# A change to a kernel

A Trainium2 kernel in Tile for eight cores. Each change is traced through the code before it is run; then its result is given, and at the end why.

## The inputs

From the reference program:

~~~python
D_MODEL = 1024
BATCH = 1
SEQ = 1024
DEPTH = 2
CHUNK = 64
N_A_LAYERS = DEPTH // 2
N_B_LAYERS = DEPTH - N_A_LAYERS
HEAD_DIM = 64
MEM_TOKENS = 256
MEM_HEADS = 4
MEM_WIDTH = MEM_HEADS * HEAD_DIM
MIX_WIDTH = D_MODEL
LRU_WIDTH = MIX_WIDTH - MEM_WIDTH
RG_BLOCKS = 8
RG_BLOCK_WIDTH = LRU_WIDTH // RG_BLOCKS
CONV_WIDTH = 4
RG_C = 8.0
SWA_HEADS = LRU_WIDTH // HEAD_DIM
SWA_KV_HEADS = 4
SWA_GROUP = SWA_HEADS // SWA_KV_HEADS
SWA_Q_WIDTH = SWA_HEADS * HEAD_DIM
SWA_KV_WIDTH = SWA_KV_HEADS * HEAD_DIM
WINDOW = 128
WINDOW_CHUNKS = WINDOW // CHUNK
BAND = WINDOW_CHUNKS * CHUNK
D_FF = 4 * D_MODEL
N_BUCKETS = 32
MAX_DISTANCE = 128
EPS = 1e-6
NEG_INF = -1e30
kernel_name = 'yoco_rglru_swa_sink_hybrid'
~~~

The reference program's inputs, by name, type and shape, before any split over the cores:

~~~text
x: bfloat16 [1, 1024, 1024]
mem: bfloat16 [1, 256, 1024]
mem_norm_g: bfloat16 [1024]
mix_norm_g: bfloat16 [2, 1024]
mlp_norm_g: bfloat16 [2, 1024]
w_mem_kv: bfloat16 [2, 1024, 512]
w_out: bfloat16 [2, 1024, 1024]
w1: bfloat16 [2, 1024, 4096]
w2: bfloat16 [2, 4096, 1024]
a_w_in: bfloat16 [1, 1024, 1792]
a_conv_w: bfloat16 [1, 4, 768]
a_conv_b: bfloat16 [1, 768]
a_gx_w: bfloat16 [1, 8, 96, 96]
a_gx_b: bfloat16 [1, 768]
a_ga_w: bfloat16 [1, 8, 96, 96]
a_ga_b: bfloat16 [1, 768]
a_lambda: bfloat16 [1, 768]
kv_norm_g: bfloat16 [1024]
w_kv_shared: bfloat16 [1024, 512]
b_w_in: bfloat16 [1, 1024, 1024]
b_sinks: bfloat16 [1, 12]
rel_bias: bfloat16 [32, 12]
final_norm_g: bfloat16 [1024]
~~~

## The kernel

This version passes the check below. Parts that the changes do not touch are left out, as marked.

~~~python
import numpy as np
from concourse import mybir, bass
from concourse.libnrt import PhysicalAddress, get_dma_mask_from_physical, logical_to_physical_core_id
from concourse.masks import make_identity
BF = mybir.dt.bfloat16
F16 = mybir.dt.float16
F32 = mybir.dt.float32
AF = mybir.ActivationFunctionType
ALU = mybir.AluOpType
AX = mybir.AxisListType
ENG = mybir.EngineType
D = 1024
EPS = 1e-6
FI = 256.0
def input_shard_spec():
    return {
        "w1": (None, None, "hbm"),
        "w2": (None, "hbm", None),
        "w_mem_kv": ("core_a", None, ("core_b", "hbm")),
    }
def _buckets(rel):
    n = -rel
    half = 16
    ret = (n < 0).astype(np.int32) * half
    n = np.abs(n)
    large = 8 + (np.log(np.maximum(n, 1) / 8) / np.log(128 / 8) * 8).astype(np.int32)
    large = np.minimum(large, half - 1)
    return ret + np.where(n < 8, n, large)
def _phys(arm, r):
    lg = arm.logical
    return logical_to_physical_core_id(lg - lg % 8 + r, arm.node_id_4, trn_type="TRN2")
def _mask(arm, a, b):
    return get_dma_mask_from_physical(_phys(arm, a), _phys(arm, b))
def _send(cc, arm, dst, src, sem, target):
    pr = _phys(arm, target)
    pa = PhysicalAddress.from_phys(pr)
    m = get_dma_mask_from_physical(arm.pa.phys, pr)
    cc.remote_dma(dst, src, remote_sem=sem, pid=pa.pnc, routing_id=pa.rid, dma_engine_mask=m)
def _inc(arm, a, b):
    return bin(_mask(arm, a, b)).count("1")
def kernel(tc, ins, outs):
    nc = tc.nc
    V, S, T, G, SP = nc.vector, nc.scalar, nc.tensor, nc.gpsimd, nc.sync
# ... lines 44 to 50 left out
    bk = _buckets(np.arange(191) - 127)
# ... lines 52 to 54 left out
    fd = nc.dram_tensor("fbias", [12, 192], BF)
    gath = nc.dram_tensor("gath", [8, 128, 1024], BF)
    with tc.sbuf_pool(name="c", bufs=1) as cp, tc.sbuf_pool(name="w", bufs=1) as wp, \
         tc.sbuf_pool(name="b", bufs=6) as bp, tc.sbuf_pool(name="m", bufs=1) as mp, \
         tc.psum_pool(name="ps", bufs=4) as pp, tc.psum_pool(name="acc", bufs=4) as ap_:
        def ps(shape, dt=F32):
            return pp.tile(shape, dt, name="ps", tag="ps")
        def acc(shape=(128, 4, 128)):
            return [ap_.tile(list(shape), F32, name="acc", tag="acc") for _ in range(2)]
        def big(shape, dt=F32, name="big"):
            return bp.tile(shape, dt, name=name, tag="big")
        ident = cp.tile([128, 128], F16, name="ident")
        identb = cp.tile([128, 128], BF, name="identb")
        identS = cp.tile([128, 128], F16, name="identS")
        onesb = cp.tile([128, 128], BF, name="onesb")
        jm = cp.tile([128, 128], BF, name="jm")
        swp = cp.tile([128, 128], F16, name="swp")
        dumm = cp.tile([1, 8], F32, name="dumm")
        kvs = cp.tile([128, 256], F16, name="kvs")
        kvg = cp.tile([128, 8, 256], F16, name="kvg")
        pk = cp.tile([128, 12], F32, name="pk")
        pkg = cp.tile([128, 8, 12], F32, name="pkg")
        hown = cp.tile([128, 9, 128], F16, name="hown")
        hoth = cp.tile([128, 9, 128], F16, name="hoth")
        psend = cp.tile([128, 1024], F16, name="psend")
        precv = cp.tile([128, 1024], F16, name="precv")
        ksend = cp.tile([128, 2, 64], F16, name="ksend")
        kh = cp.tile([128, 2, 64], F16, name="kh")
        vown = cp.tile([128, 256], F16, name="vown")
        vb0 = cp.tile([128, 256], F16, name="vb0")
        xown = cp.tile([128, 1024], BF, name="xown", tag="xown")
        xhal = big([3, 1024], BF, name="xhal")
        mt = cp.tile([128, 16], F32, name="mt")
        gr16 = cp.tile([16, 128], BF, name="gr16")
        gr = cp.tile([32, 128], BF, name="gr")
        cw30 = cp.tile([30, 128], BF, name="cw30")
        xrT = cp.tile([128, 6, 131], F16, name="xrT", tag="xrT")
        xcT = cp.tile([128, 6, 128], F16, name="xcT")
        dg = cp.tile([128, 6, 4, 128], BF, name="dg", tag="dg")
        gw = cp.tile([128, 2, 3, 2, 384], BF, name="gw", tag="gw")
        brow = cp.tile([6, 3, 128], BF, name="brow")
        bsel = cp.tile([6, 6, 128], BF, name="bsel")
        onesf = cp.tile([128, 128], F32, name="onesf")
        dgr = mp.tile([128, 128], F32, name="dgr", tag="KT")
        dgh = mp.tile([3, 4], F32, name="dgh")
        st0 = mp.tile([128, 2], F32, name="st0")
        memt = big([128, 2, 1024], BF, name="memt")
        rb = cp.tile([32, 12], BF, name="rb")
        skb = cp.tile([128, 12], BF, name="skb")
        ohf = cp.tile([32, 192], F32, name="ohf")
        ohs = cp.tile([32, 192], BF, name="ohs")
        fsb = cp.tile([12, 192], BF, name="fsb")
        wm = wp.tile([128, 8, 128], BF, name="wm")
        win = wp.tile([128, 8, 1792], BF, name="win", tag="win")
        wo = wp.tile([128, 8, 1024], BF, name="wo", tag="wo")
        gT = cp.tile([128, 48], F32, name="gT")
        gmix0, gmix1, gmem, gmlp0, gmlp1, gkv = (gT[:, 8 * i:8 * i + 8] for i in range(6))
        cwT = cp.tile([128, 30], F32, name="cwT")
        AA = cp.tile([128, 6, 9], F32, name="AA")
        HH = cp.tile([128, 6, 9], F32, name="HH")
        zz = cp.tile([128, 128], F32, name="zz")
        cs = cp.tile([128, 6], F32, name="cs")
        sk8 = cp.tile([128, 12], F32, name="sk8")
        g1 = cp.tile([128, 16], F32, name="g1")
        aw = ins["a_w_in"][0].rearrange("(k p) c -> p k c", p=128)
        def table(func):
            S.activation(dumm[:, 4:5], dumm[:, 0:1], func)
        hist = []
        def sync_dep(inst, on, why):
            tc.add_manual_dep(inst.ins, on.ins.name, mybir.DependencyInfo(mybir.DependencyClass.Sync, mybir.DependencyReason.DATA), reason=why)
        def wdma(out, in_, depth=3, after=None):
            i = SP.dma_start(out=out, in_=in_)
            if len(hist) >= depth:
                sync_dep(i, hist[-depth], "bounded prefetch")
            if after is not None:
                sync_dep(i, after, "prefetch window")
            hist.append(i)
            return i
        def load_w1(l, qs, first=None):
            out = []
            for q in qs:
                t = wp.tile([128, 8, 512], BF, name="w1", tag=f"w1{q}")
                src = ins["w1"][l].rearrange("(k p) c -> p k c", p=128)
                for h in range(2):
                    wdma(t[:, :, h * 256:h * 256 + 256], src[:, :, q * 512 + h * 256:q * 512 + h * 256 + 256], after=first)
                    first = None
                out.append(t)
            return out
        def load_w2(l):
            out = []
            for q in range(4):
                t = wp.tile([128, 4, 1024], BF, name="w2", tag=f"w2{q}")
                for h in range(2):
                    r0_ = q * 512 + h * 256
                    wdma(t[:, 2 * h:2 * h + 2, :], ins["w2"][l, r0_:r0_ + 256, :].rearrange("(k p) c -> p k c", p=128))
                out.append(t)
            return out
        def transp(xn, idn, dt):
            t = ps([128, 8, 128], dt)
            for k in range(8):
                T.transpose(t[:, k, :], xn[:, k * 128:(k + 1) * 128], idn[:])
            return t
        def evac_g(dst, src, g, k0=0, n=8, dve=5):
            w = src.shape[2]
            V.tensor_tensor(dst[:, k0:k0 + dve, :], src[:, 0:dve, :], g[:, k0:k0 + dve].unsqueeze(2).to_broadcast([128, dve, w]), ALU.mult)
            for i in range(dve, n):
                S.activation(dst[:, k0 + i, :], src[:, i, :], AF.Copy, scale=g[:, k0 + i:k0 + i + 1])
        def evac_T(dst, A, g):
            for i in range(2):
                evac_g(dst, A[i], g, 4 * i, 4, 4)
        def rstd_bcast(sq, w, tag):
            t = ps([128, w])
            for k in range(8):
                T.matmul(t[:], lhsT=onesb[:], rhs=sq[:, k, :], start=(k == 0), stop=(k == 7))
            r = mp.tile([128, w], F32, name="rb_", tag=tag)
            S.activation(r[:], t[:], AF.Sqrt, scale=1.0 / D, bias=EPS)
            V.reciprocal(r[:], r[:])
            return r
        with tc.manual_schedule(), tc.collective(
# ... lines 174 to 185 left out
            def load_gate(j, wn, sel):
                src = ins[wn][0].rearrange("(g m) h k -> m h g k", g=2)
                for m, i, p0, p1, h0 in [((0, 0, 0, 96, 0), (1, 0, 96, 128, 0), (1, 1, 0, 64, 32), (2, 1, 64, 128, 0), (2, 2, 0, 32, 64), (3, 2, 32, 128, 0))[e] for e in sel]:
                    SP.dma_start(out=gw[p0:p1, j, i, :, 96 * m:96 * m + 96], in_=src[m, h0:h0 + p1 - p0, :, :])
            def load_bias(j, bn):
                SP.dma_start(out=brow[:, j, :], in_=ins[bn][0].rearrange("(n c) -> n c", c=128))
# ... lines 192 to 201 left out
            SP.dma_start(out=gr[24:32, :], in_=ins["kv_norm_g"].rearrange("(k p) -> k p", p=128))
            SP.dma_start(out=wm[:], in_=ins["w_mem_kv"][0].rearrange("(k p) c -> p k c", p=128))
            SP.dma_start(out=win[:, :, 1536:1792], in_=aw[:, :, 1536:1792])
            wdma(win[:, :, 0:384], aw[:, :, 0:384])
            wdma(win[:, :, 384:768], aw[:, :, 384:768])
            SP.dma_start(out=rb[:], in_=ins["rel_bias"][:, :])
            SP.dma_start(out=skb[:], in_=ins["b_sinks"][0:1, :].to_broadcast([128, 12]))
            SP.dma_start(out=ohf[:], in_=oh_d[:, :])
            def load_wo(h, **kw):
                wdma(wo[:, 2 * h:2 * h + 2, :], ins["w_out"][0, 256 * h:256 * h + 256, :].rearrange("(k p) c -> p k c", p=128), depth=2, **kw)
# ... lines 212 to 220 left out
            wps = ap_.tile([128, 512], F32, name="acc", tag="acc")
            def warm(n):
                for _ in range(n):
                    T.matmul(wps[:, 0:128], lhsT=identb[:], rhs=identb[:], start=True, stop=True)
# ... lines 225 to 234 left out
            hT0 = cp.tile([128, 8, 131], F16, name="hT0", tag="hT0")
# ... lines 236 to 253 left out
            def xr_bank(b0):
                t = ps([128, 3, 131])
                for kk in (range(4), range(4, 8)):
                    for i in range(3):
                        c = 768 + (b0 + i) * 128
                        for k in kk:
                            T.matmul(t[:, i, :], lhsT=win[:, k, c:c + 128], rhs=hT0[:, k, :], start=(k == 0 and i == 0), stop=(k == 7), skip_group_check=True)
                return t
# ... lines 262 to 265 left out
            r0 = mp.tile([128, 131], F32, name="r0", tag="KS")
# ... lines 267 to 271 left out
            h0n = mp.tile([128, 8, 128], F16, name="h0n", tag="h0n")
# ... lines 273 to 279 left out
            dgm = mp.tile([128, 2, 128], F16, name="dgm", tag="vm")
            ssm_ = mp.tile([128, 2], F32, name="ssm_")
# ... lines 282 to 285 left out
            H = [slice(0, 3), slice(3, 6)]
# ... lines 287 to 296 left out
            tx = mp.tile([128, 6, 128], F16, name="tx", tag="tx")
# ... lines 298 to 300 left out
            e2 = mp.tile([128, 6, 128], F16, name="e2", tag="e2")
            b = mp.tile([128, 6, 128], F16, name="b", tag="bb")
            hl = mp.tile([128, 6, 128], F16, name="hl", tag="hl")
            ac = mp.tile([128, 6, 128], F16, name="ac", tag="ac")
            gl = mp.tile([128, 6, 128], F16, name="gl", tag="gl")
            yh = mp.tile([128, 6, 128], F16, name="yh", tag="yh")
            ya = mp.tile([128, 6, 128], F16, name="ya", tag="ya")
            yc = mp.tile([128, 6, 128], F16, name="yc", tag="yc")
            def gates(j, hf):
                tg = ps([128, 3, 128])
                T.matmul(tg[:], lhsT=brow[:, 1 + j, :], rhs=bsel[:, H[hf], :], start=True, stop=False, skip_group_check=True)
                for o in range(3):
                    src = (0, 1) if o == 0 else (0, 1, 2) if o == 1 else (1, 2)
                    for i in src:
                        T.matmul(tg[:, o, :], lhsT=gw[:, j, i, hf, o * 128:o * 128 + 128], rhs=xcT[:, 3 * hf + i, :], start=False, stop=(i == src[-1]), skip_group_check=True)
                return tg
            zs = mp.tile([128, 6], F32, name="zs")
            tg0 = [gates(0, hf) for hf in range(2)]
            wmg = mp.tile([128, 8, 128], F16, name="wmg", tag="yc")
            tm = {}
            for i in range(2):
                for q in range(2):
                    t = tm[i, q] = ap_.tile([128, 4, 128], F32, name="acc", tag="acc")
                    for k in range(4):
                        T.matmul(t[:, k, :], lhsT=memt[:, i, (4 * q + k) * 128:(4 * q + k) * 128 + 128], rhs=dgm[:, i, :], start=True, stop=True, skip_group_check=True)
            for hf in range(2):
                sl = H[hf]
                S.activation(z[:, sl, :], tg0[hf][:], AF.Tanh, scale=0.5)
                V.scalar_tensor_tensor(z[:, sl, :], z[:, sl, :], 1.0, cs[:, sl].unsqueeze(2).to_broadcast([128, 3, 128]), ALU.add, ALU.mult)
            tg1 = [gates(1, hf) for hf in range(2)]
            t = ap_.tile([128, 32], BF, name="acc", tag="acc")
            T.transpose(t[:], gr[:], identb[0:32, 0:32])
            for hf in range(2):
                sl = H[hf]
                S.activation(v[:, sl, :], z[:, sl, :], AF.Tanh)
                S.activation(e2[:, sl, :], z[:, sl, :], AF.Exp, scale=2.0)
# ... lines 337 to 339 left out
            for i, q in ((0, 0), (0, 1), (1, 0), (1, 1)):
                V.tensor_copy(mnT[:, 4 * q:4 * q + 4, i * 128:(i + 1) * 128], tm[i, q][:])
# ... lines 342 to 344 left out
                if (i, q) == (0, 0):
                    V.tensor_copy(gT[:, 16:48], t[:])
                    G.tensor_tensor(wmg[:], wm[:], gmem.unsqueeze(2).to_broadcast([128, 8, 128]), ALU.mult)
            for hf in range(2):
                sl = H[hf]
                V.scalar_tensor_tensor(tx[:, sl, :], tx[:, sl, :], 1.0, xcT[:, sl, :], ALU.add, ALU.mult)
            V.tensor_reduce(zs[:], z[:], axis=AX.X, op=ALU.add)
# ... lines 352 to 356 left out
            tkv = ap_.tile([128, 256], F32, name="acc", tag="acc")
# ... lines 358 to 360 left out
            table(AF.Exp)
            inc1 = cc.remote_dma_broadcast_einops(kvg[:], kvs[:], remote_sem=s_kv, repeat="R p f -> S p R f")
            for hf in range(2):
# ... lines 364 to 374 left out
            qm = mp.tile([128, 2, 128], F16, name="qm", tag="qm")
            t = ps([128, 2, 128])
            for c in range(2):
                for k in range(8):
                    T.matmul(t[:, c, :], lhsT=win[:, k, 1536 + c * 128:1664 + c * 128], rhs=h0n[:, k, :], start=(k == 0), stop=(k == 7))
            S.copy(qm[:], t[:])
# ... lines 381 to 388 left out
            cc.wait_inc(s_kv, inc1, acquire=[kvg[:]])
# ... lines 390 to 395 left out
            def mem_values(l):
                vm = mp.tile([128, 2, 2, 128], F16, name="vm", tag="vm")
                t = ps([128, 2, 2, 128], F16)
                for i in range(2):
                    for c in range(2):
                        T.transpose(t[:, i, c, :], kvg[:, 4 * l + 2 + c, i * 128:(i + 1) * 128], ident[:])
                S.copy(vm[:], t[:])
                return vm
            def mem_scores(l, qm):
                sb = [ap_.tile([128, 2, 256], F32, name="acc", tag="acc") for _ in range(2)]
                for h in range(4):
                    o = 64 * (h % 2)
                    T.matmul(sb[h % 2][:, h // 2, :], lhsT=qm[o:o + 64, h // 2, :], rhs=kvg[o:o + 64, 4 * l + h // 2, :], start=True, stop=True)
                return sb
            def mem_soft(sb):
                mx = mp.tile([128, 2, 2], F32, name="mx", tag="mx")
                sm = mp.tile([128, 2, 2], F32, name="sm", tag="sm")
                pe = mp.tile([128, 4, 256], F16, name="pe", tag="h0n")
                for o in range(2):
                    V.tensor_reduce(mx[:, o, :], sb[o][:], axis=AX.X, op=ALU.max)
                    V.tensor_scalar(mx[:, o, :], mx[:, o, :], -0.125, None, ALU.mult)
                    for c in range(2):
                        h = 2 * c + o
                        S.activation(pe[:, h, :], sb[o][:, c, :], AF.Exp, scale=0.125, bias=mx[:, o, c:c + 1], accum_out=sm[:, o, c:c + 1])
                return pe, sm
            def mem_norm(pe, sm):
                for o in range(2):
                    V.reciprocal(sm[:, o, :], sm[:, o, :])
                    for c in range(2):
                        (G if o else V).tensor_scalar(pe[:, 2 * c + o, :], pe[:, 2 * c + o, :], sm[:, o, c:c + 1], None, ALU.mult)
            def mem_out(pe, vm, pool=None):
                pT = mp.tile([128, 4, 2, 128], F16, name="pT", tag="sq" if pool else "bb")
                for o in range(2):
                    t = pool.tile([128, 2, 2, 128], F16, name="acc", tag="acc") if pool else ps([128, 2, 2, 128], F16)
                    for c in range(2):
                        for i in range(2):
                            T.transpose(t[:, c, i, :], pe[:, 2 * c + o, i * 128:(i + 1) * 128], ident[:])
                    if o == 0:
                        S.copy(pT[:, 0:2], t[:])
                    else:
                        V.tensor_copy(pT[:, 2:4], t[:])
                ymT = mp.tile([128, 2, 128], F16, name="ymT", tag="ymT")
                t = ps([128, 2, 128])
                for q, h in enumerate((0, 2, 1, 3)):
                    o = 64 * (h % 2)
                    for i in range(2):
                        T.matmul(t[o:o + 64, h // 2, :], lhsT=vm[:, i, h // 2, o:o + 64], rhs=pT[:, q, i, :], start=(i == 0), stop=(i == 1), skip_group_check=True)
                S.copy(ymT[:], t[:])
                return ymT
            sb = mem_scores(0, qm)
            pe, sm = mem_soft(sb)
            table(AF.Gelu_apprx_tanh)
            for n in range(6):
                V.tensor_tensor_scan(ac[:, n, :], a[:, n, :], zz[:], 1.0, ALU.mult, ALU.add)
# ... lines 450 to 455 left out
            mem_norm(pe, sm)
            for hf in range(2):
                S.activation(gl[:, H[hf], :], tgt[hf][:], AF.Gelu_apprx_tanh)
# ... lines 459 to 462 left out
            A = acc()
            for d in range(8):
                T.matmul(A[d // 4][:, d % 4, :], lhsT=xown[:, d * 128:d * 128 + 128], rhs=identb[:], start=(d % 4 == 0), stop=False, skip_group_check=True)
            def w_out0(n, rhs, ds, stop=False):
                for d in ds:
                    T.matmul(A[d // 4][:, d % 4, :], lhsT=wo[:, n, d * 128:d * 128 + 128], rhs=rhs, start=False, stop=stop, skip_group_check=True)
            ymT = mem_out(pe, vm)
            table(AF.Sqrt)
            for n in range(3):
                w_out0(n, yh[:, n, :], range(8))
            for c in range(2):
                w_out0(6 + c, ymT[:, c, :], range(8))
            for i in range(2):
                for n in range(3, 6):
                    w_out0(n, yh[:, n, :], range(4 * i, 4 * i + 4), stop=(n == 5))
            def mlp(l, A, g, w1, w2, s_h, s_p, last):
                evac_T(hown, A, g)
                xh = mp.tile([128, 8, 128], F16, name="xh", tag=("tx", "e2")[l])
                sq = mp.tile([128, 8, 128], BF, name="sq", tag="sq")
                for i in range(2):
                    S.activation(sq[:, 4 * i:4 * i + 4, :], A[i][:], AF.Square)
                def up_q(src, q, ks, t=None):
                    if t is None:
                        t = ps([128, 4, 128])
                    for k in ks:
                        for i in range(4):
                            T.matmul(t[:, i, :], lhsT=w1[q][:, k, i * 128:(i + 1) * 128], rhs=src[:, k, :], start=(k == 0 and i == 0), stop=(k == 7), skip_group_check=True)
                    return t
                def relu_q(src, f, q, t):
                    rl = mp.tile([128, 4, 128], F16, name="rl", tag="rl", bufs=2)
                    S.activation(rl[:], t[:], AF.Relu, scale=0.25)
                    V.tensor_tensor(rl[:], rl[:], src[:, 8, :].unsqueeze(1).to_broadcast([128, 4, 128]), ALU.mult)
                    V.tensor_tensor(f[:, 4 * q:4 * q + 4, :], rl[:], rl[:], ALU.mult)
# ... lines 496 to 519 left out
                def down(f, B, i, js=range(16)):
                    for j in js:
                        if last:
                            T.matmul(B[i][:].rearrange("p a b -> p (a b)"), lhsT=f[:, j, :], rhs=w2[j // 4][:, j % 4, i * 512:i * 512 + 512],
                                     start=(f is foth and j == 0), stop=(f is foth and j == 15), skip_group_check=True)
                        else:
                            for d in range(4):
                                c = (4 * i + d) * 128
                                T.matmul(B[i][:, d, :], lhsT=w2[j // 4][:, j % 4, c:c + 128], rhs=f[:, j, :],
                                         start=(f is foth and j == 0 and d == 0), stop=(f is foth and j == 15), skip_group_check=True)
                B = acc()
# ... lines 531 to 539 left out
                C = acc()
                def theirs(i):
                    T.matmul(C[i][:].rearrange("p a b -> p (a b)"), lhsT=ident[:], rhs=precv[:, i * 512:i * 512 + 512], start=False, stop=True, skip_group_check=True)
# ... lines 543 to 556 left out
            win1 = wp.tile([128, 8, 1536], BF, name="win1", tag="win")
# ... lines 558 to 561 left out
            wo1 = wp.tile([128, 8, 1024], BF, name="wo1", tag="wo")
            for h in range(4):
                wdma(wo1[:, 2 * h:2 * h + 2, :], ins["w_out"][1, 256 * h:256 * h + 256, :].rearrange("(k p) c -> p k c", p=128))
            A = mlp(0, A, gmlp0, w1, w2, s_h0, s_p0, False)
            SP.dma_start(out=fd[:, :], in_=fsb[:])
            tp = cp.tile([128, 12, 128], BF, name="tp", tag="gw")
            for h in range(2):
                SP.dma_start(out=tp[64 * h:64 * h + 64], in_=bass.AP(fd, 0, ap=[[1, 64], [192, 12], [1, 128]]))
            fng = cp.tile([128, 1024], BF, name="fng", tag="xrT")
            wdma(fng[:], ins["final_norm_g"].rearrange("(o d) -> o d", o=1).to_broadcast([128, 1024]))
            w1b = load_w1(1, range(4))
            w2b = load_w2(1)
# ... lines 574 to 577 left out
            hkv = mp.tile([128, 8, 128], F16, name="hkv", tag="hl")
            hT1 = mp.tile([128, 8, 128], F16, name="hT1", tag="ac")
            evac_T(hkv, A, g1[:, 0:8])
            sq = mp.tile([128, 8, 128], BF, name="sq", tag="sq")
# ... lines 582 to 584 left out
            x2h = mp.tile([128, 8, 128], F16, name="x2h", tag="bb")
            S.activation(x2h[:, 0:4, :], A[0][:], AF.Copy, scale=FI)
            KT = mp.tile([128, 2, 192], F16, name="KT", tag="KT")
            tk = ps([128, 2, 128])
            tv = ps([128, 256])
            for kk in (range(4), range(4, 8)):
                for k in kk:
                    for p in range(2):
                        T.matmul(tk[:, p, :], lhsT=win1[:, k, 1024 + p * 128:1152 + p * 128], rhs=hkv[:, k, :], start=(k == 0 and p == 0), stop=(k == 7), skip_group_check=True)
                for k in kk:
                    T.matmul(tv[:], lhsT=hkv[:, k, :], rhs=win1[:, k, 1280:1536], start=(k == 0), stop=(k == 7), skip_group_check=True)
            t = ps([128, 129])
            for k in range(8):
                T.matmul(t[:, 0:128], lhsT=onesb[:], rhs=sq[:, k, :], start=(k == 0), stop=(k == 7), skip_group_check=True)
            for k in range(8):
                T.matmul(t[:, 128:129], lhsT=sq[:, k, :], rhs=onesb[:, 0:1], start=(k == 0), stop=(k == 7), skip_group_check=True)
            r1 = mp.tile([128, 129], F32, name="r1", tag="rm")
# ... lines 602 to 605 left out
            def rb_(n):
                return r1[:, 0:128].unsqueeze(1).to_broadcast([128, n, 128])
            V.tensor_tensor(KT[:, :, 64:192], tk[:], rb_(2), ALU.mult)
            G.tensor_copy(ksend[:], KT[:, :, 128:192])
# ... lines 610 to 618 left out
            qm = mp.tile([128, 2, 128], F16, name="qm", tag="qm")
            qT = mp.tile([128, 6, 128], F16, name="qT", tag="ya")
            def q_bank(p):
                t = ps([128, 3, 128])
                for j in range(3):
                    for k in range(8):
                        T.matmul(t[:, j, :], lhsT=win1[:, k, (3 * p + j) * 128:(3 * p + j) * 128 + 128], rhs=hT1[:, k, :], start=(k == 0), stop=(k == 7))
                V.tensor_tensor(qT[:, 3 * p:3 * p + 3, :], t[:], rb_(3), ALU.mult)
# ... lines 627 to 638 left out
            KS = mp.tile([128, 2, 192], F16, name="KS", tag="KS")
            V.tensor_copy(KT[:, :, 0:64], kh[:])
            t = ps([128, 2, 192])
            T.matmul(t[:], lhsT=swp[:], rhs=KT[:], start=True, stop=True)
            V.tensor_copy(KS[:], t[:])
            PP = cp.tile([128, 2, 12, 128], F16, name="PP", tag="dg")
            P, PT = PP[:, 0], PP[:, 1]
            nm = mp.tile([128, 12], F32, name="nm")
            ssm = mp.tile([128, 12], F32, name="ssm")
            es = mp.tile([128, 12], F32, name="es")
            yT = mp.tile([128, 6, 128], F16, name="yT", tag="yc")
            def hsl(bk):
                h0 = (bk // 2) * 6 + bk % 2
                return h0, slice(h0, h0 + 5, 2)
            def swa_scores(bk):
                par = bk % 2
                h0, hs = hsl(bk)
                o = 64 * par
                sb = ps([128, 3, 128])
                T.matmul(sb[:], lhsT=jm[:], rhs=tp[:, hs, :], start=True, stop=False, skip_group_check=True)
                for j in range(3):
                    h = h0 + 2 * j
                    g = h // 3
                    kt = KT if g % 2 == par else KS
                    for c in range(2):
                        T.matmul(sb[64 * c:64 * c + 64, j, :], lhsT=qT[o:o + 64, h // 2, 64 * c:64 * c + 64], rhs=kt[o:o + 64, g // 2, 64 * c:64 * c + 128],
                                 start=False, stop=(j == 2), skip_group_check=True)
                return sb
            def swa_max(bk, sb):
                h0, hs = hsl(bk)
                V.tensor_reduce(nm[:, hs], sb[:], axis=AX.X, op=ALU.max)
                V.scalar_tensor_tensor(nm[:, hs], nm[:, hs], -0.125, sk8[:, hs], ALU.mult, ALU.min)
                G.tensor_tensor(es[:, hs], nm[:, hs], sk8[:, hs], ALU.subtract)
            def swa_exp(bk, sb):
                h0, hs = hsl(bk)
                for j in range(3):
                    h = h0 + 2 * j
                    S.activation(P[:, h, :], sb[:, j, :], AF.Exp, scale=0.125, bias=nm[:, h:h + 1], accum_out=ssm[:, h:h + 1])
                S.activation(es[:, hs], es[:, hs], AF.Exp)
            def swa_norm(bk):
                h0, hs = hsl(bk)
                V.tensor_tensor(ssm[:, hs], ssm[:, hs], es[:, hs], ALU.add)
                V.reciprocal(ssm[:, hs], ssm[:, hs])
                for j in range(3):
                    h = h0 + 2 * j
                    V.tensor_scalar(P[:, h, :], P[:, h, :], ssm[:, h:h + 1], None, ALU.mult)
            def swa_trans(bk):
                h0, hs = hsl(bk)
                t = ps([128, 3, 128], F16)
                for j in range(3):
                    T.transpose(t[:, j, :], P[:, h0 + 2 * j, :], ident[:])
                (S.copy if bk % 2 else V.tensor_copy)(PT[:, hs, :], t[:])
            def swa_pv(p):
                t = ps([128, 3, 128])
                for g in (2 * p, 2 * p + 1):
                    for c in range(2):
                        vv = vb0 if c == 0 else vown
                        for h, n in ((3 * g, 2), (3 * g + 1, 1)):
                            o = 64 * (h % 2)
                            j = h // 2 - 3 * p
                            T.matmul(t[o:o + 64, j:j + n, 64 * c:64 * c + 64], lhsT=vv[:, 64 * g:64 * g + 64], rhs=PT[:, h:h + 2 * n - 1:2, 64 * c:64 * c + 64],
                                     start=True, stop=True, skip_group_check=True)
                if p == 0:
                    V.tensor_copy(yT[:, 0:3, :], t[:])
                else:
                    V.tensor_copy(yT[:, 3:6, :], t[:])
            s0 = swa_scores(0)
            s1 = swa_scores(1)
            swa_max(0, s0)
            swa_exp(0, s0)
            swa_max(1, s1)
            swa_exp(1, s1)
            mem_norm(pe, sm)
            s2 = swa_scores(2)
            swa_norm(0)
            swa_max(2, s2)
            swa_exp(2, s2)
            s3 = swa_scores(3)
            swa_norm(1)
            swa_max(3, s3)
            swa_trans(0)
            swa_exp(3, s3)
            ymT = mem_out(pe, vm1[0], ap_)
# ... lines 722 to 724 left out
            A = acc()
            for i in range(2):
                T.matmul(A[i][:], lhsT=ident[:], rhs=x2h[:, 4 * i:4 * i + 4, :], start=True, stop=False, skip_group_check=True)
            swa_trans(2)
            swa_norm(3)
            for n, y in ((6, ymT[:, 0, :]), (7, ymT[:, 1, :]), (0, yT[:, 0, :]), (1, yT[:, 1, :]), (2, yT[:, 2, :])):
                for d in range(8):
                    T.matmul(A[d // 4][:, d % 4, :], lhsT=wo1[:, n, d * 128:d * 128 + 128], rhs=y, start=False, stop=False, skip_group_check=True)
                if n == 1:
                    swa_trans(3)
                    table(AF.Sqrt)
            swa_pv(1)
            for i in range(2):
                for n in range(3, 6):
                    for d in range(4):
                        c = (4 * i + d) * 128
                        T.matmul(A[i][:, d, :], lhsT=wo1[:, n, c:c + 128], rhs=yT[:, n, :], start=False, stop=(n == 5), skip_group_check=True)
            A = mlp(1, A, gmlp1, w1b, w2b, s_h1, s_p1, True)
            oown = cp.tile([128, 1024], BF, name="oown", tag="xown")
            fs = mp.tile([128, 4], F32, name="fs")
            fj = mp.tile([128, 512], F16, name="fj", tag="tx")
            xg = big([128, 512], F32, name="xg")
            F = [A[i][:].rearrange("p a b -> p (a b)") for i in range(2)]
# ... lines 748 to 768 left out
~~~

## The check

Each version is built for the chip and then run in the instruction-level simulator with its race detector on. The run must end, and the outputs must be finite and agree with the reference within bounds. A version can fail by a data race, a semaphore race, a deadlock, NaN or inf, wrong values, a read of memory that it has not written, or a refusal by the build. The simulator fills memory that was never written with NaN and refuses most reads of bytes that still belong to an earlier tile. Tile gives a tile its slot at its first write; tiles of one tag take their slots in the order in which the code first writes them, while other ready work may be reordered; a deadlock over slots is found when the kernel is built. The race detector takes semaphore waits and drains, with what follows from them, as order. Queue order serves between TensorE's matmuls and transposes, except in the row-tile case below; on another engine it does not order a compute instruction's write after an earlier compute instruction's read, whatever the distance. It also counts as data races, when nothing orders them, two engines on one PSUM bank and 32-partition quadrant, reads included; two matmuls from different row tiles of one tiling mode into one bank and quadrant; and two Pool instructions in which different Q7 cores both read or both write the same 16 partitions, the cores being counted from each operand's start partition. A wait on an engine's compute instruction covers its earlier compute instructions. Most reads of SBUF or PSUM bytes last written under another tensor's name are refused, padding included.

## Change 1, to the kernel above

~~~diff
--- before.py
+++ after.py
@@ -201,9 +201,9 @@
             SP.dma_start(out=gr[8:24, :], in_=ins["mlp_norm_g"].rearrange("l (k p) -> (l k) p", p=128))
             SP.dma_start(out=gr[24:32, :], in_=ins["kv_norm_g"].rearrange("(k p) -> k p", p=128))
             SP.dma_start(out=wm[:], in_=ins["w_mem_kv"][0].rearrange("(k p) c -> p k c", p=128))
-            SP.dma_start(out=win[:, :, 1536:1792], in_=aw[:, :, 1536:1792])
             wdma(win[:, :, 0:384], aw[:, :, 0:384])
             wdma(win[:, :, 384:768], aw[:, :, 384:768])
+            SP.dma_start(out=win[:, :, 1536:1792], in_=aw[:, :, 1536:1792])
             SP.dma_start(out=rb[:], in_=ins["rel_bias"][:, :])
             SP.dma_start(out=skb[:], in_=ins["b_sinks"][0:1, :].to_broadcast([128, 12]))
             SP.dma_start(out=ohf[:], in_=oh_d[:, :])
@@ -327,9 +327,11 @@
                 sl = H[hf]
                 S.activation(z[:, sl, :], tg0[hf][:], AF.Tanh, scale=0.5)
                 V.scalar_tensor_tensor(z[:, sl, :], z[:, sl, :], 1.0, cs[:, sl].unsqueeze(2).to_broadcast([128, 3, 128]), ALU.add, ALU.mult)
+            t = ps([128, 32], BF)
+            T.transpose(t[:], gr[:], identb[0:32, 0:32])
             tg1 = [gates(1, hf) for hf in range(2)]
-            t = ap_.tile([128, 32], BF, name="acc", tag="acc")
-            T.transpose(t[:], gr[:], identb[0:32, 0:32])
+            V.tensor_copy(gT[:, 16:48], t[:])
+            G.tensor_tensor(wmg[:], wm[:], gmem.unsqueeze(2).to_broadcast([128, 8, 128]), ALU.mult)
             for hf in range(2):
                 sl = H[hf]
                 S.activation(v[:, sl, :], z[:, sl, :], AF.Tanh)
@@ -338,17 +340,12 @@
             for hf in range(2):
                 S.activation(a[:, H[hf], :], z[:, H[hf], :], AF.Exp)
             for i, q in ((0, 0), (0, 1), (1, 0), (1, 1)):
+                if (i, q) == (0, 1):
+                    V.tensor_reduce(zs[:], z[:], axis=AX.X, op=ALU.add)
                 V.tensor_copy(mnT[:, 4 * q:4 * q + 4, i * 128:(i + 1) * 128], tm[i, q][:])
                 if q:
                     sl = H[i]
                     V.scalar_tensor_tensor(v[:, sl, :], e2[:, sl, :], 1.0, v[:, sl, :], ALU.add, ALU.mult)
-                if (i, q) == (0, 0):
-                    V.tensor_copy(gT[:, 16:48], t[:])
-                    G.tensor_tensor(wmg[:], wm[:], gmem.unsqueeze(2).to_broadcast([128, 8, 128]), ALU.mult)
-            for hf in range(2):
-                sl = H[hf]
-                V.scalar_tensor_tensor(tx[:, sl, :], tx[:, sl, :], 1.0, xcT[:, sl, :], ALU.add, ALU.mult)
-            V.tensor_reduce(zs[:], z[:], axis=AX.X, op=ALU.add)
             S.activation(pk[:, 0:6], zs[:], AF.Exp)
             table(AF.Sqrt)
             for i in range(2):
@@ -358,8 +355,11 @@
             for k in range(8):
                 T.matmul(tkv[:], lhsT=wmg[:, k, :], rhs=mnT[:, k, :], start=(k == 0), stop=(k == 7))
             S.copy(kvs[:], tkv[:])
-            table(AF.Exp)
+            table(AF.Gelu_apprx_tanh)
             inc1 = cc.remote_dma_broadcast_einops(kvg[:], kvs[:], remote_sem=s_kv, repeat="R p f -> S p R f")
+            for hf in range(2):
+                sl = H[hf]
+                V.scalar_tensor_tensor(tx[:, sl, :], tx[:, sl, :], 1.0, xcT[:, sl, :], ALU.add, ALU.mult)
             for hf in range(2):
                 sl = H[hf]
                 V.tensor_tensor(b[:, sl, :], e2[:, sl, :], tx[:, sl, :], ALU.mult)
@@ -372,20 +372,23 @@
             load_wo(3)
             w1 = load_w1(0, range(4))
             w2 = load_w2(0)
+            tgt = []
+            for hf in range(2):
+                t = ps([128, 3, 128])
+                for i in range(3):
+                    c = (hf * 3 + i) * 128
+                    for k in range(8):
+                        T.matmul(t[:, i, :], lhsT=win[:, k, c:c + 128], rhs=h0n[:, k, :], start=(k == 0), stop=(k == 7))
+                tgt.append(t)
+            for hf in range(2):
+                S.activation(gl[:, H[hf], :], tgt[hf][:], AF.Gelu_apprx_tanh)
             qm = mp.tile([128, 2, 128], F16, name="qm", tag="qm")
             t = ps([128, 2, 128])
             for c in range(2):
                 for k in range(8):
                     T.matmul(t[:, c, :], lhsT=win[:, k, 1536 + c * 128:1664 + c * 128], rhs=h0n[:, k, :], start=(k == 0), stop=(k == 7))
             S.copy(qm[:], t[:])
-            tgt = []
-            for hf in range(2):
-                t = ps([128, 3, 128])
-                for i in range(3):
-                    c = (hf * 3 + i) * 128
-                    for k in range(8):
-                        T.matmul(t[:, i, :], lhsT=win[:, k, c:c + 128], rhs=h0n[:, k, :], start=(k == 0), stop=(k == 7))
-                tgt.append(t)
+            table(AF.Exp)
             cc.wait_inc(s_kv, inc1, acquire=[kvg[:]])
             cc.wait_inc(s_rg, inc, acquire=[pkg[:]])
             V.tensor_scalar(g1[:, 0:8], gkv, FI, None, ALU.mult)
@@ -418,63 +421,61 @@
                         h = 2 * c + o
                         S.activation(pe[:, h, :], sb[o][:, c, :], AF.Exp, scale=0.125, bias=mx[:, o, c:c + 1], accum_out=sm[:, o, c:c + 1])
                 return pe, sm
-            def mem_norm(pe, sm):
-                for o in range(2):
-                    V.reciprocal(sm[:, o, :], sm[:, o, :])
-                    for c in range(2):
-                        (G if o else V).tensor_scalar(pe[:, 2 * c + o, :], pe[:, 2 * c + o, :], sm[:, o, c:c + 1], None, ALU.mult)
-            def mem_out(pe, vm, pool=None):
-                pT = mp.tile([128, 4, 2, 128], F16, name="pT", tag="sq" if pool else "bb")
-                for o in range(2):
-                    t = pool.tile([128, 2, 2, 128], F16, name="acc", tag="acc") if pool else ps([128, 2, 2, 128], F16)
-                    for c in range(2):
-                        for i in range(2):
-                            T.transpose(t[:, c, i, :], pe[:, 2 * c + o, i * 128:(i + 1) * 128], ident[:])
-                    if o == 0:
-                        S.copy(pT[:, 0:2], t[:])
-                    else:
-                        V.tensor_copy(pT[:, 2:4], t[:])
+            def mem_norm(pe, sm, o):
+                V.reciprocal(sm[:, o, :], sm[:, o, :])
+                for c in range(2):
+                    V.tensor_scalar(pe[:, 2 * c + o, :], pe[:, 2 * c + o, :], sm[:, o, c:c + 1], None, ALU.mult)
+            def mem_T(pe, pT, o, pool, eng):
+                t = pool.tile([128, 2, 2, 128], F16, name="acc", tag="acc") if pool else ps([128, 2, 2, 128], F16)
+                for c in range(2):
+                    for i in range(2):
+                        T.transpose(t[:, c, i, :], pe[:, 2 * c + o, i * 128:(i + 1) * 128], ident[:])
+                eng(pT[:, 2 * o:2 * o + 2], t[:])
+            def mem_pv(pT, vm, pool):
                 ymT = mp.tile([128, 2, 128], F16, name="ymT", tag="ymT")
-                t = ps([128, 2, 128])
+                t = pool.tile([128, 2, 128], F32, name="acc", tag="acc") if pool else ps([128, 2, 128])
                 for q, h in enumerate((0, 2, 1, 3)):
                     o = 64 * (h % 2)
                     for i in range(2):
                         T.matmul(t[o:o + 64, h // 2, :], lhsT=vm[:, i, h // 2, o:o + 64], rhs=pT[:, q, i, :], start=(i == 0), stop=(i == 1), skip_group_check=True)
-                S.copy(ymT[:], t[:])
-                return ymT
+                return ymT, t
+            for n in range(6):
+                V.tensor_tensor_scan(ac[:, n, :], a[:, n, :], zz[:], 1.0, ALU.mult, ALU.add)
             sb = mem_scores(0, qm)
             pe, sm = mem_soft(sb)
-            table(AF.Gelu_apprx_tanh)
-            for n in range(6):
-                V.tensor_tensor_scan(ac[:, n, :], a[:, n, :], zz[:], 1.0, ALU.mult, ALU.add)
             vm = mem_values(0)
             m8 = mt[:, 0:8].unsqueeze(1).to_broadcast([128, 6, 8])
             V.scalar_tensor_tensor(AA[:, :, 1:9], pkg[:, :, 0:6].rearrange("p r n -> p n r"), -1.0, m8, ALU.add, ALU.mult)
             V.tensor_tensor(HH[:, :, 1:9], pkg[:, :, 6:12].rearrange("p r n -> p n r"), m8, ALU.mult)
             V.tensor_scalar(AA[:, :, 1:9], AA[:, :, 1:9], 1.0, None, ALU.add)
             V.tensor_tensor_scan(HH[:].rearrange("p n s -> p (n s)"), AA[:].rearrange("p n s -> p (n s)"), HH[:].rearrange("p n s -> p (n s)"), 0.0, ALU.mult, ALU.add)
-            mem_norm(pe, sm)
-            for hf in range(2):
-                S.activation(gl[:, H[hf], :], tgt[hf][:], AF.Gelu_apprx_tanh)
+            A = acc()
+            for d in range(8):
+                T.matmul(A[d // 4][:, d % 4, :], lhsT=xown[:, d * 128:d * 128 + 128], rhs=identb[:], start=(d % 4 == 0), stop=False, skip_group_check=True)
+            def warm2(n):
+                t = ps([128, 128])
+                for _ in range(n):
+                    T.matmul(t[:], lhsT=identb[:], rhs=identb[:], start=True, stop=True)
+            def w_out0(n, rhs, ds, stop=False):
+                for d in ds:
+                    T.matmul(A[d // 4][:, d % 4, :], lhsT=wo[:, n, d * 128:d * 128 + 128], rhs=rhs, start=False, stop=stop, skip_group_check=True)
+            warm2(14)
+            pT = mp.tile([128, 4, 2, 128], F16, name="pT", tag="bb")
             for hf in range(2):
                 for n in range(3 * hf, 3 * hf + 3):
                     V.scalar_tensor_tensor(ya[:, n, :], ac[:, n, :], HH[:, n, 8:9], hl[:, n, :], ALU.mult, ALU.add)
                 V.tensor_tensor(yh[:, H[hf], :], ya[:, H[hf], :], gl[:, H[hf], :], ALU.mult)
-            A = acc()
-            for d in range(8):
-                T.matmul(A[d // 4][:, d % 4, :], lhsT=xown[:, d * 128:d * 128 + 128], rhs=identb[:], start=(d % 4 == 0), stop=False, skip_group_check=True)
-            def w_out0(n, rhs, ds, stop=False):
-                for d in ds:
-                    T.matmul(A[d // 4][:, d % 4, :], lhsT=wo[:, n, d * 128:d * 128 + 128], rhs=rhs, start=False, stop=stop, skip_group_check=True)
-            ymT = mem_out(pe, vm)
+                mem_norm(pe, sm, hf)
+                for n in range(3 * hf, 3 * hf + 3):
+                    w_out0(n, yh[:, n, :], range(8))
+                mem_T(pe, pT, hf, None, (S.copy, V.tensor_copy)[hf])
+            ymT, t = mem_pv(pT, vm, None)
+            S.copy(ymT[:], t[:])
             table(AF.Sqrt)
-            for n in range(3):
-                w_out0(n, yh[:, n, :], range(8))
-            for c in range(2):
-                w_out0(6 + c, ymT[:, c, :], range(8))
-            for i in range(2):
-                for n in range(3, 6):
-                    w_out0(n, yh[:, n, :], range(4 * i, 4 * i + 4), stop=(n == 5))
+            warm2(6)
+            for i in range(2):
+                for c in range(2):
+                    w_out0(6 + c, ymT[:, c, :], range(4 * i, 4 * i + 4), stop=(c == 1))
             def mlp(l, A, g, w1, w2, s_h, s_p, last):
                 evac_T(hown, A, g)
                 xh = mp.tile([128, 8, 128], F16, name="xh", tag=("tx", "e2")[l])
@@ -517,6 +518,9 @@
                     t = ps([12, 192])
                     T.matmul(t[:], lhsT=rb[:], rhs=ohs[:], start=True, stop=True)
                     V.tensor_copy(fsb[:], t[:])
+                    load_bias_table()
+                    for h in range(4):
+                        wdma(wo1[:, 2 * h:2 * h + 2, :], ins["w_out"][1, 256 * h:256 * h + 256, :].rearrange("(k p) c -> p k c", p=128))
                 def down(f, B, i, js=range(16)):
                     for j in js:
                         if last:
@@ -559,18 +563,15 @@
                 c0, c1 = ((1024, 1536), (0, 512), (512, 1024))[h]
                 src = ins["w_kv_shared"] if h == 0 else ins["b_w_in"][0][:, c0:c1]
                 wdma(win1[:, :, c0:c1], src.rearrange("(k p) c -> p k c", p=128))
+            tp = cp.tile([128, 12, 128], BF, name="tp", tag="gw")
             wo1 = wp.tile([128, 8, 1024], BF, name="wo1", tag="wo")
-            for h in range(4):
-                wdma(wo1[:, 2 * h:2 * h + 2, :], ins["w_out"][1, 256 * h:256 * h + 256, :].rearrange("(k p) c -> p k c", p=128))
+            def load_bias_table():
+                SP.dma_start(out=fd[:, :], in_=fsb[:])
+                for h in range(2):
+                    SP.dma_start(out=tp[64 * h:64 * h + 64], in_=bass.AP(fd, 0, ap=[[1, 64], [192, 12], [1, 128]]))
             A = mlp(0, A, gmlp0, w1, w2, s_h0, s_p0, False)
-            SP.dma_start(out=fd[:, :], in_=fsb[:])
-            tp = cp.tile([128, 12, 128], BF, name="tp", tag="gw")
-            for h in range(2):
-                SP.dma_start(out=tp[64 * h:64 * h + 64], in_=bass.AP(fd, 0, ap=[[1, 64], [192, 12], [1, 128]]))
             fng = cp.tile([128, 1024], BF, name="fng", tag="xrT")
             wdma(fng[:], ins["final_norm_g"].rearrange("(o d) -> o d", o=1).to_broadcast([128, 1024]))
-            w1b = load_w1(1, range(4))
-            w2b = load_w2(1)
             G.memset(jm[:], 0.0)
             G.affine_select(out=jm[:, 0:64], in_=jm[:, 0:64], compare_op=ALU.not_equal, fill=1.0, base=-63, pattern=[[1, 64]], channel_multiplier=1)
             G.affine_select(out=jm[:, 64:128], in_=jm[:, 64:128], compare_op=ALU.not_equal, fill=1.0, base=64 - 191, pattern=[[1, 64]], channel_multiplier=1)
@@ -587,17 +588,26 @@
             KT = mp.tile([128, 2, 192], F16, name="KT", tag="KT")
             tk = ps([128, 2, 128])
             tv = ps([128, 256])
-            for kk in (range(4), range(4, 8)):
-                for k in kk:
+            def kproj(ks):
+                for k in ks:
                     for p in range(2):
                         T.matmul(tk[:, p, :], lhsT=win1[:, k, 1024 + p * 128:1152 + p * 128], rhs=hkv[:, k, :], start=(k == 0 and p == 0), stop=(k == 7), skip_group_check=True)
-                for k in kk:
+            def vproj(ks):
+                for k in ks:
                     T.matmul(tv[:], lhsT=hkv[:, k, :], rhs=win1[:, k, 1280:1536], start=(k == 0), stop=(k == 7), skip_group_check=True)
+            kproj(range(4))
+            vproj(range(4))
             t = ps([128, 129])
-            for k in range(8):
-                T.matmul(t[:, 0:128], lhsT=onesb[:], rhs=sq[:, k, :], start=(k == 0), stop=(k == 7), skip_group_check=True)
-            for k in range(8):
-                T.matmul(t[:, 128:129], lhsT=sq[:, k, :], rhs=onesb[:, 0:1], start=(k == 0), stop=(k == 7), skip_group_check=True)
+            for k in range(4):
+                T.matmul(t[:, 0:128], lhsT=onesb[:], rhs=sq[:, k, :], start=(k == 0), stop=False, skip_group_check=True)
+            for k in range(4):
+                T.matmul(t[:, 128:129], lhsT=sq[:, k, :], rhs=onesb[:, 0:1], start=False, stop=False, skip_group_check=True)
+            kproj(range(4, 8))
+            for k in range(4, 8):
+                T.matmul(t[:, 0:128], lhsT=onesb[:], rhs=sq[:, k, :], start=False, stop=(k == 7), skip_group_check=True)
+            for k in range(4, 8):
+                T.matmul(t[:, 128:129], lhsT=sq[:, k, :], rhs=onesb[:, 0:1], start=False, stop=(k == 7), skip_group_check=True)
+            vproj(range(4, 8))
             r1 = mp.tile([128, 129], F32, name="r1", tag="rm")
             S.activation(r1[:], t[:], AF.Sqrt, scale=1.0 / D, bias=EPS)
             table(AF.Exp)
@@ -606,7 +616,7 @@
             def rb_(n):
                 return r1[:, 0:128].unsqueeze(1).to_broadcast([128, n, 128])
             V.tensor_tensor(KT[:, :, 64:192], tk[:], rb_(2), ALU.mult)
-            G.tensor_copy(ksend[:], KT[:, :, 128:192])
+            ksi = G.tensor_copy(ksend[:], KT[:, :, 128:192])
             S.activation(vown[:], tv[:], AF.Copy, scale=rc)
             S.activation(x2h[:, 4:8, :], A[1][:], AF.Copy, scale=FI)
             for arm in tc.SwitchCoreId([ENG.Pool], n=256):
@@ -616,6 +626,8 @@
                     _send(cc, arm, vb0[0:64, :], vown[64:128, :], s_hal, rk + 1)
                 if rk > 0:
                     cc.wait_inc(s_hal, 2 * _inc(arm, rk - 1, rk), acquire=[kh[:], vb0[:]])
+            w1b = load_w1(1, range(4), first=ksi)
+            w2b = load_w2(1)
             qm = mp.tile([128, 2, 128], F16, name="qm", tag="qm")
             qT = mp.tile([128, 6, 128], F16, name="qT", tag="ya")
             def q_bank(p):
@@ -637,10 +649,14 @@
             T.matmul(t[64:128, :], lhsT=ident[0:64, 0:64], rhs=vown[0:64, :], start=True, stop=True)
             S.copy(vb0[64:128, :], t[64:128, :])
             KS = mp.tile([128, 2, 192], F16, name="KS", tag="KS")
+            pT = mp.tile([128, 4, 2, 128], F16, name="pT", tag="sq")
+            mem_norm(pe, sm, 0)
             V.tensor_copy(KT[:, :, 0:64], kh[:])
+            warm2(8)
             t = ps([128, 2, 192])
             T.matmul(t[:], lhsT=swp[:], rhs=KT[:], start=True, stop=True)
             V.tensor_copy(KS[:], t[:])
+            mem_norm(pe, sm, 1)
             PP = cp.tile([128, 2, 12, 128], F16, name="PP", tag="dg")
             P, PT = PP[:, 0], PP[:, 1]
             nm = mp.tile([128, 12], F32, name="nm")
@@ -687,7 +703,7 @@
                 t = ps([128, 3, 128], F16)
                 for j in range(3):
                     T.transpose(t[:, j, :], P[:, h0 + 2 * j, :], ident[:])
-                (S.copy if bk % 2 else V.tensor_copy)(PT[:, hs, :], t[:])
+                (S.copy if bk > 1 else V.tensor_copy)(PT[:, hs, :], t[:])
             def swa_pv(p):
                 t = ps([128, 3, 128])
                 for g in (2 * p, 2 * p + 1):
@@ -702,43 +718,46 @@
                     V.tensor_copy(yT[:, 0:3, :], t[:])
                 else:
                     V.tensor_copy(yT[:, 3:6, :], t[:])
-            s0 = swa_scores(0)
-            s1 = swa_scores(1)
-            swa_max(0, s0)
-            swa_exp(0, s0)
-            swa_max(1, s1)
-            swa_exp(1, s1)
-            mem_norm(pe, sm)
-            s2 = swa_scores(2)
+            sc = [swa_scores(i) for i in range(2)]
+            swa_max(0, sc[0])
+            swa_exp(0, sc[0])
+            swa_max(1, sc[1])
+            swa_exp(1, sc[1])
+            mem_T(pe, pT, 0, ap_, S.copy)
+            sc.append(swa_scores(2))
+            swa_max(2, sc[2])
+            swa_exp(2, sc[2])
+            mem_T(pe, pT, 1, ap_, V.tensor_copy)
+            sc.append(swa_scores(3))
             swa_norm(0)
-            swa_max(2, s2)
-            swa_exp(2, s2)
-            s3 = swa_scores(3)
+            swa_max(3, sc[3])
+            swa_exp(3, sc[3])
+            ymT, t = mem_pv(pT, vm1[0], ap_)
+            S.copy(ymT[:], t[:])
+            table(AF.Sqrt)
+            A = acc()
+            for i in range(2):
+                T.matmul(A[i][:], lhsT=ident[:], rhs=x2h[:, 4 * i:4 * i + 4, :], start=True, stop=False, skip_group_check=True)
+            def w_out1(n, y, ds, stop=False):
+                for d in ds:
+                    T.matmul(A[d // 4][:, d % 4, :], lhsT=wo1[:, n, d * 128:d * 128 + 128], rhs=y, start=False, stop=stop, skip_group_check=True)
+            warm2(6)
+            swa_trans(0)
             swa_norm(1)
-            swa_max(3, s3)
-            swa_trans(0)
-            swa_exp(3, s3)
-            ymT = mem_out(pe, vm1[0], ap_)
+            w_out1(6, ymT[:, 0, :], range(8))
+            w_out1(7, ymT[:, 1, :], range(8))
             swa_trans(1)
             swa_norm(2)
             swa_pv(0)
-            A = acc()
-            for i in range(2):
-                T.matmul(A[i][:], lhsT=ident[:], rhs=x2h[:, 4 * i:4 * i + 4, :], start=True, stop=False, skip_group_check=True)
             swa_trans(2)
             swa_norm(3)
-            for n, y in ((6, ymT[:, 0, :]), (7, ymT[:, 1, :]), (0, yT[:, 0, :]), (1, yT[:, 1, :]), (2, yT[:, 2, :])):
-                for d in range(8):
-                    T.matmul(A[d // 4][:, d % 4, :], lhsT=wo1[:, n, d * 128:d * 128 + 128], rhs=y, start=False, stop=False, skip_group_check=True)
-                if n == 1:
-                    swa_trans(3)
-                    table(AF.Sqrt)
+            for n in range(3):
+                w_out1(n, yT[:, n, :], range(8))
+            swa_trans(3)
             swa_pv(1)
             for i in range(2):
                 for n in range(3, 6):
-                    for d in range(4):
-                        c = (4 * i + d) * 128
-                        T.matmul(A[i][:, d, :], lhsT=wo1[:, n, c:c + 128], rhs=yT[:, n, :], start=False, stop=(n == 5), skip_group_check=True)
+                    w_out1(n, yT[:, n, :], range(4 * i, 4 * i + 4), stop=(n == 5))
             A = mlp(1, A, gmlp1, w1b, w2b, s_h1, s_p1, True)
             oown = cp.tile([128, 1024], BF, name="oown", tag="xown")
             fs = mp.tile([128, 4], F32, name="fs")
~~~

### Trace

1. Hunks in order.
 - Load order: the `win[:, :, 1536:1792]` DMA goes after two `wdma` loads.
 - Gains: transpose of `gr` moves from an `acc` bank to a `ps` bank, ahead of `tg1`; `gT[:, 16:48]` and `wmg` (tag `yc`) come earlier; the `zs` reduce comes earlier, the `tx` update later.
 - Gelu: `tgt` and `gl` precede `qm`; tables swap.
 - Memory attention: `mem_norm` per `o`, all on VectorE; `mem_out` splits into `mem_T` and `mem_pv`; scans move up; `warm2` added; the `A` sum of layer 0 is reordered.
 - In `mlp`: `load_bias_table()` and the `wo1` loads join the `fsb` block; `tp` (tag `gw`) is declared earlier.
 - `w1b`, `w2b` loads move after the halo block, behind `ksi`.
 - K/V projections and the two sums in `t` [128,129] interleave.
 - Layer 1: `pT` (tag `sq`), `sc` list, `w_out1`, copy engines by `bk > 1`.

2. Win load. All readers of columns 1536:1792 (`qm` matmuls) remain far below the DMA in code, under the same name. The plain DMA is outside `hist`, so the `wdma` chain keeps its entries. Nothing here reads sooner.

3. Gain transpose. `ps` has four slots: `tg0[0]`, `tg0[1]`, `t`, `tg1[0]`, and `tg1[1]` is the fifth. Can TensorE stall for ever on the fifth? It needs an earlier bank freed; the readers of `tg0`, `S.activation(z[:, sl, :], tg0[hf][:], AF.Tanh, scale=0.5)`, stand before it and need only `tg0`. So it frees. `gates` uses its own local `tg`, so `t` is still the transpose at `V.tensor_copy(gT[:, 16:48], t[:])`. Shape: `gr` [32,128] BF gives [128,32] BF, identity [32,32]. The 32 elements are an even unit-step run, the case in which the Trainium skill's PSUM page puts every 2-byte transpose element at its own address.

4. `wmg` earlier on Pool: it reads `wm` and `gmem` = `gT[:, 16:24]`, written by the copy one line above. Operands are SBUF, all starting at partition 0, so the cores keep their own partitions. Tag `yc`: `yc` then `wmg` then `yT`; declaration order is unchanged, and the visible code of the y section never writes `yc`.

5. `zs` reads `z` after both halves of the `scalar_tensor_tensor`; `pk` follows it. `tx` is updated before `V.tensor_tensor(b[:, sl, :], e2[:, sl, :], tx[:, sl, :], ALU.mult)`, in the loop directly above it. The tanh that fills `tx` lies in line 337 or near, left out, but it precedes both positions.

6. `acc` banks in layer 0 from `tm` up to `mlp`: `tm` 4, `tkv` 1, `sb` 2, `A` 2. With the transpose gone, `tkv` takes a bank freed by the first `mnT` copy, `sb` the next ones, and `A` the remaining `tm` bank and `tkv`. All these readers stand earlier in code (`S.copy(kvs[:], tkv[:])`). No cycle.

7. `gl` before `qm`: `tgt` two banks and `t` one; three live at most, and `gl` frees two. `pe` takes tag `h0n` after the last `h0n` matmul (`qm`), which is still earlier. `gl` is read in the later `yh` multiply, same name.

8. Scans: `ac` from `a` and `zz`, both complete before; `ya` reads `ac`, `HH`, `hl` later. Does hf=0 of the new loop use only ready data? `yh[:, H[0]]` needs `HH` (scan printed above) and `gl`. `mem_norm(pe, sm, 0)` scales heads 0 and 2; `mem_T(...,0)` transposes `pe[:, 2c+0]`, heads 0, 2, into `pT[:, 0:2]`. hf=1: heads 1, 3 into `pT[:, 2:4]`. `mem_pv` enumerates (0,2,1,3) as q=0..3, matching. `pT` takes tag `bb` after `b`, whose readers are in the earlier, partly omitted scan lines.

9. Layer 0 accumulation. `A` starts with `start=(d % 4 == 0)` per bank: d=0 clears the bits of bank 0, d=1..3 find them clear and overwrite. Then n=0..2, 3..5 and 6, 7 all add, each `d` exactly eight times; stop falls on c=1. Eight chunks, as before. `w_out0(n, yh...)` of hf=1 follows its `yh` write. Result only reordered.

10. `warm2`: one `ps` bank, repeated `start=True` matmuls with `identb`, never read. Its last access is on TensorE, so the bank releases without another engine. Each call adds one tile, closed at once.

11. `mlp` block. The lines around `T.matmul(t[:], lhsT=rb[:], rhs=ohs[:]...)` are partly left out, condition included; it sits one level inside `mlp`. `load_bias_table`, `tp` and `wo1` are bound before `mlp(0,...)` is called, so the names exist. `wo1` writes wait for `w_out0` to finish with `wo`, whose code is above; `tp` waits for `gates` on `gw`, also above. `fd` is written from `fsb` after the copy, then read; the greatest index is 63 + 11·192 + 127 = 2302, inside 2304. Is `wo1` read before its load? Layer 1 reads come after `mlp(0)`. A second run of this block in `mlp(1)` cannot be excluded from print, but `fsb` serves only layer 1 attention.

12. Weight loads: `load_w1(1, range(4), first=ksi)`. `ksi` is the instruction returned by `G.tensor_copy(ksend...)`, issued before the core switch; SP waits for it, and it needs only `KT`, from `tk` and `r1`. Those need `win1`, loaded earlier on SP, so no loop. The tags `w1q`, `w2q` wait on `mlp(0)` readers. First readers in `mlp(1)` are later in code.

13. Interleaved sums in `t` [128,129]. Question: does the second group's clear destroy the first? Column 128's first matmul now has `start=False`, and the only clear is k=0 of columns 0:128. The PSUM page of the Trainium skill says a matmul without the flag overwrites where the bit is clear and adds where set; column 128's bit is cleared with the whole 2 KiB bank by k=0, so its k=0 overwrites and 1..7 add. Columns 0:128 continue with `start=False` at k=4. Correct. `tk` and `tv` are other banks: `kproj` starts at k=0,p=0, `vproj` at k=0.

14. Layer 1 PSUM. `sc` holds four `ps` banks. `warm2(6)` is the fifth: it needs `sc[0]`, freed by `swa_exp(0)`, earlier. `swa_trans(0)`, `swa_trans(1)`, `swa_pv(0)` need `sc[1..3]`, freed by exps printed earlier. Before that `warm2(8)` and the `KS` bank are free by `V.tensor_copy(KS[:], t[:])`. `acc`: `sb` 2, `mem_T` 2, `mem_pv` 1, `A` 2. `mem_T` takes the banks of the old `A`, last read by `x2h[:, 4:8, :]` or earlier; `mem_pv` and `A` take `sb` banks and a `mem_T` bank, whose readers precede.

15. Layer 1 order: norm(0) before trans(0), norm(1) before trans(1), norm(2) before trans(2), norm(3) before trans(3). `swa_pv(0)` uses heads 0..5, from bk 0 and 1, both transposed; `swa_pv(1)` heads 6..11 after trans(2), trans(3). `yT[:, 0:3]` is copied before `w_out1(0..2)`. `mem_norm` needs layer 1's `pe`, `sm`; their making is left out (627 to 638), above the new calls. `pT` takes tag `sq` once the `t` sums have read `sq`. Engine switches from ScalarE to VectorE read PSUM legally.

16. Weighing: no fault follows from the printed lines. The riskiest new access is column 128 of `t`, closed by `start=False` under the k=0 clear; next is the earlier `wo1` write, closed by `w_out0` standing above `mlp`. Remaining doubt is in the omitted `mlp` condition. A pass is expected.

Verdict before the run: it passes the check (chance of passing: 84 in 100).

### Result

The version passed the check.

## Why change 1 passed

A near version deadlocked:

~~~text
concourse.bass_interp.DeadlockException: Deadlock detected!
Tile acc_446 (needed by I-447, InstMatmult from kernel.py::331) is waiting for a slot of tag 'acc' (without tag= or offset=, a tile's tag is its name) of pool 'acc' (bufs=4); all of that tag's slots are held by acc_422, acc_427, acc_432, acc_437.
If the tiles on a line above must be live at the same time, raise bufs= for their tag or give some of them another tag.
Core 0, ins I-449, InstMatmult from kernel.py::311 deadlocked waiting for instruction I-447, InstMatmult from kernel.py::331 to start in instruction I-449
[cut]
~~~

From that version to this one:

~~~diff
--- before.py
+++ after.py
@@ -328,5 +328,5 @@
                 S.activation(z[:, sl, :], tg0[hf][:], AF.Tanh, scale=0.5)
                 V.scalar_tensor_tensor(z[:, sl, :], z[:, sl, :], 1.0, cs[:, sl].unsqueeze(2).to_broadcast([128, 3, 128]), ALU.add, ALU.mult)
-            t = ap_.tile([128, 32], BF, name="acc", tag="acc")
+            t = ps([128, 32], BF)
             T.transpose(t[:], gr[:], identb[0:32, 0:32])
             tg1 = [gates(1, hf) for hf in range(2)]
~~~

The easiest place to break is the transpose of `gr`, now issued before `tg1`. The four `tm` tiles already hold every slot of tag `acc`, and their readers, the `V.tensor_copy(mnT...)` copies, now stand after `V.tensor_copy(gT[:, 16:48], t[:])`, which needs the transpose. `t = ps([128, 32], BF)` keeps it right: the bank comes from another pool. There `tg0` takes two slots, `t` a third and `tg1` two, one more than four. The last reuses a `tg0` bank, freed by `S.activation(z[:, sl, :], tg0[hf][:], AF.Tanh, scale=0.5)`, printed earlier and needing nothing later.

The near version differs only in `t = ap_.tile([128, 32], BF, name="acc", tag="acc")`. Its message names `acc_446`, needed by I-447, waiting while acc_422, acc_427, acc_432 and acc_437 hold the tag: likely the four `tm` tiles. I-449, likely a `gates` matmul, waits for I-447 to start. The message's printed part does not show the VectorE half of the cycle; the code does.

In the kernel before the change the same `acc` line was safe because the `gT` copy stood after the (0, 0) `mnT` copy, which freed a slot first. The rule, from the code and the message: a tile gets its slot at its first write, so when its tag is full, at least one holder's readers must not wait behind that write's own consumer.

On a chip. No chip run of this version is shown, and a pass in the simulator leaves that open.

The trace in hindsight. The forecast was right. Step 3 decided it: it counted five `ps` tiles against four slots and closed the fifth with the Tanh reads of `tg0`. Step 6 counted `acc` with the transpose gone, but did not say that an `acc` bank at the new place would deadlock. Step 5 guessed where the tanh filling `tx` stands. Step 11 rested on the left-out condition in `mlp`; steps 14 and 15 on left-out lines for layer 1's `sb`, `pe` and `sm`. The result settles, for this simulator, the doubt about the `mlp` block and the early `wo1` loads.

To carry over. When a PSUM tile's first write and its evacuating copy both move ahead of the copies that free a full tag, check whether the tile still draws from that tag. If it moves to another pool, count that pool's live tiles and find the earlier read that frees each reused slot.
